# A change to a kernel

A Trainium2 kernel in raw Bass. Each change is traced through the code before it is run; then its result is given, and at the end why.

## The inputs

From the reference program:

~~~python
D_MODEL = 1024
BATCH = 1
SEQ = 512
DEPTH = 2
CHUNK = 64
N_MIXERS = 2
RWKV_HEAD = 64
RWKV_HEADS = D_MODEL // RWKV_HEAD
DECAY_LORA = 64
AAA_LORA = 64
MV_LORA = 32
GATE_LORA = 160
GN_EPS = 64e-5
CONV_WIDTH = 31
FFN_CONV_WIDTH = 3
D_FF = 2816
MEM_TOKENS = 256
XATTN_HEADS = 4
XATTN_HEAD_DIM = D_MODEL // XATTN_HEADS
NORM_EPS = 1e-6
LN_EPS = 1e-5
DEPTH_2 = 1
Q_BLOCK = 128
GLA_HEADS = 4
GLA_DK = 64
GLA_DV = 128
GLA_LOWRANK = 16
GLA_TAU = 16.0
FOX_HEADS = 8
FOX_HD = 64
CONV_W = 3
EPS = 1e-6
GLA_WIDTH = GLA_HEADS * GLA_DV
FOX_WIDTH = FOX_HEADS * FOX_HD
IN_SPLITS = (GLA_HEADS * GLA_DK, GLA_HEADS * GLA_DK, GLA_WIDTH, GLA_WIDTH, GLA_LOWRANK,
             FOX_WIDTH, FOX_WIDTH, FOX_WIDTH, FOX_HEADS, D_MODEL, D_MODEL)
IN_COLS = sum(IN_SPLITS)
IN_OFFSETS = tuple(int(v) for v in np.cumsum(IN_SPLITS)[:-1])
_drawn_inputs = setup_inputs
def setup_inputs(seed=0):
    out = dict(first_inputs(seed))
    for name, value in second_inputs(seed + 1).items():
        if name != "x":
            out[name + "_2"] = value
    return out
def setup_inputs(seed=0):
    import zlib
    import numpy as np
    out = dict(_drawn_inputs(seed))
    spreads = {}
    factors = {'mem_norm_g': 4.211,
     'norm_xattn_g': 6.365,
     'rwkv_w1': 2.908,
     'rwkv_w2': 2.832,
     'rwkv_ln_b': 3.326,
     'conv_b_in': 4.234,
     'conv_ln_b': 4.352,
     'conv_b_out': 2.736,
     'norm_mix_g_2': 3.566,
     'gla_alpha_b_2': 3.462,
     'gla_out_norm_g_2': 8.0,
     'fox_q_norm_g_2': 8.0,
     'fox_k_norm_g_2': 8.0,
     'gate_b_2': 3.801,
     'norm_ffn_g_2': 12.033,
     'conv_b_2': 16.646,
     'norm_final_g_2': 7.821}
    for name, (base, spread) in spreads.items():
        noise = np.random.default_rng([zlib.crc32(name.encode()), seed]).standard_normal(out[name].shape)
        drawn = base * np.exp(spread * noise) if base else spread * noise
        out[name] = __import__('jax').numpy.asarray(drawn.astype(out[name].dtype))
    for name, factor in factors.items():
        out[name] = (out[name] * factor).astype(out[name].dtype)
    return out
~~~

## The kernel

This version passes the check below. Parts that the changes do not touch are left out, as marked.

~~~python
from contextlib import ExitStack
import numpy as np
import concourse.bass as bass
from concourse import mybir
F32 = mybir.dt.float32
F32R = mybir.dt.float32r
ALU = mybir.AluOpType
ACT = mybir.ActivationFunctionType
AX = mybir.AxisListType
P = 128
D = 1024
KT = D // P
T = 512
# ... lines 14 to 18 left out
CH = 64
NCH = T // CH
CONVW = 31
# ... lines 22 to 92 left out
class Chain:
    def __init__(self, eng, sem):
        self.eng, self.sem, self.base, self.n, self.at = eng, sem, 0, 0, None
    def step(self, ins):
        ins.then_inc(self.sem, 1)
        self.n += 1
    def wait(self, back=0):
        v = self.base + self.n - back
        self.eng.wait_ge(self.sem, v if self.at is None else self.at + v)
    def enter(self, i, stride):
        self.base, self.n, self.at = self.base + self.n, 0, i * stride
    def leave(self, rounds, stride):
        assert self.n == stride, (self.n, stride)
        self.base, self.n, self.at = self.base + stride * rounds, 0, None
# ... lines 107 to 113 left out
    def norm(self, stage, split=True):
        n = KT if split else 0
        self.take(stage, sq=KT, rstd=1, split=n, val=n)
    def __call__(self, stage, what):
        return self.first[stage, what]
def build_program(nc, dram):
    plan = Plan()
# ... lines 121 to 132 left out
        plan.take(stage, tile=n)
# ... lines 134 to 173 left out
    with ctx:
# ... lines 175 to 177 left out
        def at(name, shape, dtype, offset):
            assert offset + size(shape) <= nc.sbuf_usable_end, (name, offset)
            return nc.alloc_sbuf_tensor_at(name, shape, dtype, offset=offset)
# ... lines 181 to 184 left out
        def sem(name):
            return ctx.enter_context(nc.semaphore(name))
# ... lines 187 to 192 left out
        acth = place("acth", [P, KT, T], F32R)
# ... lines 194 to 200 left out
        tmp = place("tmp", [P, 2, T])
        sq_at = cursor[0]
        sq = place("sq", [P, 2, T])
        rstd_at = cursor[0]
        rstd = place("rstd", [P, T])
        zone = cursor[0]
        ident, ones, blk64 = (common[:, j * P:(j + 1) * P] for j in range(3))
        b_eps, b_ln, b_gn, b_rn, b_q, b_eps2 = (eps[:, j:j + 1] for j in range(6))
        MU = {"r": 0, "w": 1, "k": 2, "v": 3, "a": 4, "g": 5}
# ... lines 210 to 215 left out
        seq = {n: place("seq_" + n, [P, 16, 4, CH]) for n in "wakr"}
        v_at = cursor[0]
        seq["v"] = place("seq_v", [P, 16, 4, CH])
        yx_at = cursor[0]
        mixl = {0: place("mixl", [P, KT, T], F32R), 1: actl}
        mixh = {0: at("mixh", [P, KT, T], F32R, v_at), 1: acth}
        bsel = at("bsel", [P, 4, P], F32, rstd_at)
        midh = at("midh", [P, T], F32R, sq_at)
        parts = at("parts", [P, KT, T], F32, v_at - 32768)
        gbuf = at("gbuf", [P, 2, T], F32, v_at - 16384)
        midl = at("midl", [P, T], F32R, sq_at + 2048)
        gmidh = place("gmidh", [P, 2, T], F32R)
        gmidl = place("gmidl", [P, 2, T], F32R)
        bonus = place("bonus", [8, 2, T])
        plast = place("plast", [P, 16, 4])
        selk = place("selk", [P, 4, 8])
        kk, cs = (at("prep_" + n, [P, 4, T], F32, xt_at + 8192 * j) for j, n in enumerate(("kk", "cs")))
        pp, pi, pt = (at("prep_" + n, [P, 2, T], F32, yx_at + 4096 * j) for j, n in enumerate(("pp", "pi", "pt")))
        room = [[act_at, act_at + 32768], [yx_at, yx_at + 16384], [xt_at, xt_at + 16384], [tmp_at, tmp_at + 10240]]
        def core(name, shape):
            r = next(r for r in room if r[0] + size(shape) <= r[1])
            r[0] += size(shape)
            return at("core_" + name, shape, F32, r[0] - size(shape))
# ... lines 239 to 245 left out
        c_core = core("consts", [P, CONST_COLS["c_core"]])
        BB, KB, VB = (core(n, [P, 4, P]) for n in ("bb", "kb", "vb"))
        XX, UU, SS = (core(n, [P, 4, P]) for n in ("x", "u", "s"))
        VT, AD, ND, T1, AO32, AO64 = (both(n, [P, 4, P]) for n in ("vt", "ad", "nd", "t1", "ao32", "ao64"))
        CC = both("c", [P, 4, CH])
# ... lines 251 to 258 stand in the diff
        vals = place("vals", [P, KT, MEM])
        vtok = place("vtok", [P, 2, D])
        delta1 = place("delta1", [P, 2, T])
        smax, snegm, ssum, srec = (place("soft_" + n, [P, 4, 4]) for n in ("max", "negm", "sum", "rec"))
        cursor[0] = zone + 32768
# ... lines 264 to 268 left out
        assert cursor[0] == yx_at
        cursor[0] = yx_at + 2048
# ... lines 271 to 273 left out
        headl = at("headl", [P, KT, T], F32R, zone + 32768)
        cursor[0] = zone
# ... lines 276 to 279 left out
        delta2 = at("delta2", [P, 2, T], F32, cu_at)
        acc_y, acc_x = (at("acc_" + n, [P, T], F32, cu_at + 8256 + 2048 * j) for j, n in enumerate("yx"))
        cursor[0] = zone + 49152
# ... lines 283 to 287 left out
        cursor[0] = zone + 24576
# ... lines 289 to 314 left out
        yh, yl = at("yh", [P, KT, T], F32R, zone), at("yl", [P, KT, T], F32R, zone + 16384)
        delta4 = at("delta4", [P, 2, T], F32, zone + 32768)
# ... lines 317 to 319 left out
        psum = ctx.enter_context(nc.psum_tensor("psum", [P, 8, T], F32))
        bank = [psum[:, i, :] for i in range(8)]
# ... lines 322 to 330 left out
        evacuated = sem("evacuated")
        omu_ready, h_ready, part_ready = sem("omu_ready"), sem("h_ready"), sem("part_ready")
        sq_ready, sq_used = sem("sq_ready"), sem("sq_used")
        rstd_ready = sem("rstd_ready")
        val_ready, hi_ready, lo_ready = sem("val_ready"), sem("hi_ready"), sem("lo_ready")
# ... lines 336 to 338 left out
        bsel_in, kss_ready, rn_ready, bsel_mm, kk_ready = (
            sem(n) for n in ("bsel_in", "kss_ready", "rn_ready", "bsel_mm", "kk_ready"))
        scan_ready, decay_ready = sem("scan_ready"), sem("decay_ready")
        bonus_mm = sem("bonus_mm")
        prep_done = sem("prep_done")
# ... lines 344 to 350 stand in the diff
        vt_mm, vt_ready = sem("vt_mm"), sem("vt_ready")
        sc_mm, smax_ready, p_exp, p_ready = sem("sc_mm"), sem("smax_ready"), sem("p_exp"), sem("p_ready")
        pt_mm, pt_v, pt_a = sem("pt_mm"), sem("pt_v"), sem("pt_a")
        conv_ready, gate_ready = sem("conv_ready"), sem("gate_ready")
        diag_ready, tap_mm, tap_ready = sem("diag_ready"), sem("tap_mm"), sem("tap_ready")
# ... lines 356 to 367 left out
        UC = SLOTS
        SC = 2
        def numbered(*names):
            return {n: 2 * j + 1 for j, n in enumerate(names)}
# ... lines 372 to 397 left out
        def _(pool):
            pool.sem_inc(split_done, UC)
            pool.memset(zero[:, :], 0.0).then_inc(zero_ready, 1)
            pool.wait_ge(zero_ready, 1)
            with pool.Fori(0, UNITS // SLOTS) as i:
                for s in range(SLOTS):
                    pool.wait_ge(units_used, i * SLOTS + s + 1)
                    pool.wait_ge(raw_in[s], i * 16 + 16)
                    pool.tensor_tensor(wh[:, s, :], raw[:, s, :],
                                       zero[:, :].to_broadcast([P, BLOCKS * P]), ALU.add).then_inc(split_hi, 1)
# ... lines 408 to 411 left out
        def _(pe):
            pe.sem_inc(units_used, UC)
            pe.sem_inc(sq_used, SC)
            pe.sem_inc(core_pe, NCPE)
            pe.sem_inc(bonus_mm, SC)
# ... lines 417 to 425 left out
            def part(stage, k):
                pe.wait_ge(lo_ready, plan(stage, "split") + k + 1 + SC)
# ... lines 428 to 627 left out
            def prepare(r, ahead, what, groups=(0, 1)):
# ... lines 629 to 631 left out
                for g in groups:
# ... lines 633 to 642 left out
                    for j, q in enumerate((2 * g, 2 * g + 1)):
# ... lines 644 to 663 left out
            for j in range(KT):
                u, t = UNIT0["g2"] + j // 4, plan("g2", "tile") + j
                part("gmid", 1)
                if j % 4 == 0:
                    split_unit(u)
                free_bank(t)
                for b in range(2):
# ... lines 671 to 696 stand in the diff
            def values_by_token(l):
                for mt in range(2):
                    for c in range(2):
                        for j in range(4):
                            ins = pe.transpose(bank[4 + 2 * mt + c][:, j * P:(j + 1) * P],
# ... lines 702 to 710 left out
            def attention(l):
# ... lines 712 to 718 left out
                dense(f"q{l}", f"norm_x{l}", acth, actl, units=4)
# ... lines 720 to 722 left out
                dense(f"q{l}", f"norm_x{l}", acth, actl, units=4, skip=4)
# ... lines 724 to 959 left out
        def _(act):
# ... lines 961 to 979 left out
            def mix_part(k, name):
                act.activation(parts[:, k, :], x(k), ACT.Identity,
                               scale=omu[:, bass.ds(k + MU[name] * KT, 1)]).then_inc(part_ready, 1)
            def high_part(stage, to, n=T, count=KT, before=None, then=None):
                g0, v0 = plan(stage, "split"), plan(stage, "val")
# ... lines 985 to 1005 left out
            def deltas(stage, buf, per, bias=None, skip=0, count=8):
                t0, x0 = plan(stage, "tile"), plan(stage, "x") + skip
                with act.Fori(0, count // 4) as i:
                    for s in range(4):
# ... lines 1010 to 1012 left out
                        act.activation(buf[:, s % 2, :], bank_of(t0 + s)[:, :], ACT.Identity,
                                       bias=bias(i * 4 + s) if bias else 0.0).then_inc(evacuated, 1)
            def deltas_normed(stage, buf, per, norm, gain=None, split=True, bias=None):
                t0, x0, sq0 = plan(stage, "tile"), plan(stage, "x"), plan(norm, "sq")
                g0, v0 = (plan(norm, "split"), plan(norm, "val")) if split else (0, 0)
                n = 2 if gain else 1
                with act.Fori(0, 2) as i:
                    for s in range(4):
# ... lines 1021 to 1023 left out
                        act.activation(buf[:, s % 2, :], bank_of(t0 + s)[:, :], ACT.Identity,
                                       bias=bias(i * 4 + s) if bias else 0.0).then_inc(evacuated, 1)
                        act.wait_ge(x_ready, i * 4 + (x0 + s + 1 + SC))
                        for j in range(n):
                            act.wait_ge(sq_used, i * (4 * n) + (sq0 + n * s + j + 1))
                            hold()
                            act.activation(sq[:, (n * s + j) % 2, :], x(i * 4 + s), ACT.Square,
                                           scale=pc(gain, i * 4 + s) if j else 1.0).then_inc(sq_ready, 1)
# ... lines 1032 to 1069 left out
            g0, v0 = plan("mixk", "split"), plan("mixk", "val")
            for n in range(4):
# ... lines 1072 to 1074 left out
                stage, bias, to, full = (("w2", "w0", "w", 2), ("a2", "a0", "a", 9))[n // 2]
                for j in range(4 * (n % 2), 4 * (n % 2) + 4):
# ... lines 1077 to 1080 left out
                    half, q = divmod(j, 4)
# ... lines 1082 to 1092 left out
            for s in range(4):
                for j in (2 * s, 2 * s + 1):
                    act.wait_ge(sq_used, plan("knorm", "sq") + j + 1)
                    act.activation(sq[:, j % 2, :].rearrange("p (c t) -> p c t", t=CH),
                                   seq["k"][:, 8 * (j // 4):8 * (j // 4) + 8, j % 4, :], ACT.Square,
                                   scale=pc("k_k", j)).then_inc(sq_ready, 1)
# ... lines 1099 to 1105 left out
            for p in range(4):
# ... lines 1107 to 1112 left out
                for j in (2 * p, 2 * p + 1):
# ... lines 1114 to 1117 left out
                    act.activation(w_, w_, ACT.Exp, scale=-RSQRT_E).then_inc(decay_ready, 1)
            act.wait_ge(prep_done, 4 + 1)
            act.dma_start(c_core[:, :], dram["c_core"]).then_inc(ccore_in, 16)
            act.sem_inc(core_a, NCA)
            def two(ap):
                return ap.rearrange("p (q t) -> p q t", q=2)
            def core_load(r, ahead):
# ... lines 1125 to 1133 left out
                act.activation(AR[c][:, :, P:192], seq["r"][:, it, :, :], ACT.Identity).then_inc(pro_a, 1)
# ... lines 1135 to 1145 left out
            def core_round(r, last=False):
# ... lines 1147 to 1181 left out
                for g in range(2):
                    pe_step("Y", g)
                    hold()
                    act.activation(seq["r"][:, index(r), 2 * g:2 * g + 2, :], two(bank[4 * g + 2][:, 0:P]),
# ... lines 1186 to 1200 left out
            act.dma_start(c_post[:, :, :], dram["c_post"].rearrange("p (k m) -> p k m", k=4)).then_inc(cpost_in, 16)
            for j in range(KT):
                if j % 4 == 3:
                    act.wait_ge(units_used, UNIT0["g2"] + j // 4 + 1 + UC)
                else:
                    act.wait_ge(tile_full, 16 + 3 * (j // 4) + j % 4)
# ... lines 1207 to 1233 stand in the diff
                rsqrt(stage, b_eps, MEM)
                high_part(stage, memh, MEM)
            deltas("o", delta0, 1, count=4)
            act.wait_ge(mem_in[0], 16)
            memory_norm(0)
            deltas("o", delta0, 1, skip=4, count=4)
            def evac(stage, to, func=ACT.Identity, n=T, count=None, skip=0, bias=None):
# ... lines 1241 to 1246 left out
            def stream_norm(l):
# ... lines 1248 to 1253 left out
                high_part(stage, acth)
# ... lines 1255 to 1265 left out
            def attention(l):
                def exps(h):
                    act.wait_ge(smax_ready, 4 * l + h + 1)
                    for tt in range(4):
                        ins = act.activation(prob[:, h % 2, tt, :],
                                             bank[4 + tt // 2][:, (tt % 2) * MEM:(tt % 2 + 1) * MEM], ACT.Exp,
                                             bias=snegm[:, h, tt:tt + 1], scale=1.0 / 16,
# ... lines 1273 to 1279 left out
                for h in range(4):
# ... lines 1281 to 1284 left out
                    for j in range(2 * h, 2 * h + 2):
# ... lines 1286 to 1288 left out
                        act.activation(tmp[:, (g0 + j) % 2, :], bank_of(t), ACT.Identity).then_inc(evacuated, 1)
                        act.wait_ge(evacuated, t + 1 + UC)
                        act.activation(headh[:, j, :], tmp[:, (g0 + j) % 2, :], ACT.Identity).then_inc(hi_ready, 1)
                deltas_normed(f"xo{l}", delta1, 1, f"norm_ffn{l}")
            def ffn(l):
                total_rms(f"norm_ffn{l}")
                up, c0 = f"up{l}", plan(f"up{l}", "conv")
                g0, v0 = plan(up, "split"), plan(up, "val")
                per = 2 if l < 2 else 1
                with act.Fori(0, FT // 2) as i:
# ... lines 1299 to 1302 left out
                    for s in range(2):
                        act.wait_ge(val_ready, i * 2 + (v0 + s + 1))
                        hold()
                        act.activation(hidh[:, i * 2 + s, :], tmp[:, (g0 + s) % 2, :],
                                       ACT.Identity).then_inc(hi_ready, 1)
# ... lines 1308 to 1311 left out
            def convolution():
                act.wait_ge(x_ready, plan("down0", "x") + KT + SC)
# ... lines 1314 to 1316 left out
                def gated(first, rounds):
                    u0, t0 = UNIT0["cin"] + 4 * first, plan("cin", "tile")
                    with act.Fori(0, rounds) as i:
                        for s in range(4):
# ... lines 1321 to 1323 left out
                            if s % 2:
                                ins = act.activation(glu[:, k, :], bank_of(t0 + s), ACT.Sigmoid,
                                                     bias=pc("conv_b_in", k + KT))
                            else:
                                ins = act.activation(gp[:, k, CONVW - 1:], bank_of(t0 + s), ACT.Identity,
                                                     bias=pc("conv_b_in", k))
# ... lines 1330 to 1334 left out
                def diagonals(k0):
                    for s in range(2):
                        for j in range(PETAPS):
                            ins = act.activation(diag[s][:, j, :], ident, ACT.Identity,
                                                 scale=pc("conv_dw", (k0 + s) * CONVW + j))
                        ins.then_inc(diag_ready, 1)
                def taps(k0):
                    for s in range(2):
                        act.wait_ge(tap_mm, k0 + s - 1)
                        act.activation(ub[:, k0 + s, :], bank[6 + s], ACT.Identity,
                                       bias=pc("conv_dw_b", k0 + s)).then_inc(tap_ready, 1)
# ... lines 1346 to 1359 left out
                with act.Fori(0, KT // 2) as i:
                    for s in range(2):
# ... lines 1362 to 1365 left out
                        chain.step(act.activation(tmp[:, (g0 + s) % 2, :], ub[:, i * 2 + s, :], ACT.Silu,
                                                  bias=pc("conv_ln_b", i * 2 + s)))
# ... lines 1368 to 1377 left out
            def hybrid():
# ... lines 1379 to 1417 left out
                def fox_rms(j):
# ... lines 1419 to 1423 left out
                    for s in range(2):
                        chain.wait(1 - s)
                        act.activation(frs[:, s, :], frs[:, s, :], ACT.Exp, bias=b_q if j < 4 else 0.0,
                                       scale=-0.5).then_inc(frs_ready, 1)
                def gla_square(h):
                    act.wait_ge(sq_used, plan("gla", "sq") + h + 1)
                    act.wait_ge(go_mm, h + 1)
                    act.activation(sq[:, h % 2, :], bank[6 + h % 2], ACT.Square).then_inc(sq_ready, 1)
                def gla_rms(h):
                    act.wait_ge(sq_used, plan("gla", "sq") + h + 1 + SC)
# ... lines 1434 to 1436 left out
                    chain.wait()
                    act.activation(frs[:, h % 2, :], frs[:, h % 2, :], ACT.Exp, scale=-0.5).then_inc(gla_scale, 1)
# ... lines 1439 to 1464 left out
                def fox_exps(h):
# ... lines 1466 to 1468 left out
                    for qt in range(4):
                        b, o = ((4, 0), (4, P), (5, 0), (6, 0))[qt]
                        n = (qt + 1) * P
                        ins = act.activation(fp[:, h % 2, FOX_OFF[qt]:FOX_OFF[qt] + n], bank[b][:, o:o + n], ACT.Exp,
                                             bias=fneg[:, h, qt:qt + 1], accum_out=fsum[:, h, qt:qt + 1])
# ... lines 1474 to 1477 left out
                for h in range(4):
                    act.activation(acth[:, h, :], gr[:, h, :], ACT.Identity).then_inc(hi_ready, 1)
                fox_exps(1)
                g0 = plan("fox", "split")
                for h in range(8):
# ... lines 1483 to 1490 left out
                    act.activation(tmp[r, (g0 + p) % 2, :], bank[3 + 4 * (h % 2)][r, :],
                                   ACT.Identity).then_inc(fo_a, 1)
                    if h % 2:
                        act.wait_ge(fo_a, h + 1)
                        act.activation(acth[:, 4 + p, :], tmp[:, (g0 + p) % 2, :], ACT.Identity).then_inc(hi_ready, 1)
                high_part("branch", yh)
                deltas_normed("out2", delta4, 1, "norm_ffn2")
            def last_norm():
                total_rms("last")
                for k in range(0, KT, 2):
                    act.wait_ge(x_ready, plan("last", "x") + k + 2 + SC)
# ... lines 1502 to 1510 left out
            ffn(2)
            last_norm()
        @block.vector
        def _(dve):
            dve.sem_inc(x_ready, SC)
# ... lines 1516 to 1522 stand in the diff
                return bank[t % 4]
            def lows(stage, h, l, i, n=T):
                g = plan(stage, "split")
                for s in range(2):
                    dve.wait_ge(hi_ready, i * 2 + (g + s + 1))
                    dve.tensor_tensor(l[:, i * 2 + s, 0:n], tmp[:, (g + s) % 2, 0:n],
                                      h[:, i * 2 + s, 0:n].bitcast(F32), sub).then_inc(lo_ready, 1)
            def normed(stage, source, gain, h=None, l=None, n=T):
                dve.wait_ge(rstd_ready, plan(stage, "rstd") + 1)
                with dve.Fori(0, KT // 2) as i:
                    for s in range(2):
                        dve.wait_ge(lo_ready, i * 2 + (plan(stage, "split") + s + 1))
                        dve.scalar_tensor_tensor(
                            out=tmp[:, (plan(stage, "split") + s) % 2, 0:n], in0=source(i * 2 + s),
                            scalar=gain(i * 2 + s), in1=rstd[:, 0:n], op0=mul, op1=mul).then_inc(val_ready, 1)
                    lows(stage, h or acth, l or actl, i, n)
            def residual(stage, buf, skip=0, count=KT):
                t0 = plan(stage, "tile") + skip
                with dve.Fori(0, count // 2) as i:
                    for s in range(2):
                        xk = xt[:, i * 2 + (skip + s), 1:T + 1]
                        dve.wait_ge(evacuated, i * 2 + (t0 + s + 1 + UC))
                        dve.tensor_tensor(xk, xk, buf[:, s, :], add).then_inc(x_ready, 1)
            def residual_normed(stage, buf, norm, gain, acc, col=0):
# ... lines 1547 to 1550 left out
                chain.wait()
                with dve.Fori(0, KT // 2) as i:
                    for s in range(2):
# ... lines 1554 to 1556 left out
                        dve.tensor_tensor(xk, xk, buf[:, s, :], add).then_inc(x_ready, 1)
                        dve.wait_ge(x_ready, i * 2 + (x0 + s + 1 + SC))
                        if gain:
                            dve.wait_ge(lo_ready, i * 2 + (g0 + s + 1))
                            dve.tensor_scalar(t_, xk, pc(gain[0], k + col), pc(gain[1], k) if n == 2 else None,
                                              mul, mul if n == 2 else ALU.bypass).then_inc(val_ready, 1)
                        for j, b in enumerate(acc):
                            dve.wait_ge(sq_ready, i * (2 * n) + (sq0 + n * s + j + 1))
                            dve.wait_ge(sq_used, i * (2 * n) + (sq0 + n * (s - 1) + j + 1 + SC))
                            dve.tensor_tensor(b[:, :], b[:, :], sq[:, (n * s + j) % 2, :], add).then_inc(sq_used, 1)
                        if gain:
                            dve.wait_ge(hi_ready, i * 2 + (g0 + s + 1))
                            dve.tensor_tensor(actl[:, k, :], t_, acth[:, k, :].bitcast(F32), sub).then_inc(lo_ready, 1)
# ... lines 1570 to 1575 left out
            dve.tensor_scalar(omu[:, 6 * KT:7 * KT], par[:, PCOL["k_a"]:PCOL["k_a"] + KT], -1.0, 1.0,
                              mul, add).then_inc(omu_ready, 1)
            chain.step(dve.memset(rstd[:, :], 0.0))
            chain.wait()
            for k in range(KT):
                dve.wait_ge(sq_ready, plan("norm0", "sq") + k + 1)
                dve.wait_ge(sq_used, plan("norm0", "sq") + k + SC)
                dve.tensor_tensor(rstd[:, :], rstd[:, :], sq[:, k % 2, :], add).then_inc(sq_used, 1)
# ... lines 1584 to 1590 left out
            def mix(m, name):
# ... lines 1592 to 1596 left out
                if name in "wagk":
                    with dve.Fori(0, KT // 2) as i:
                        for s in range(2):
# ... lines 1600 to 1602 left out
                            dve.scalar_tensor_tensor(out=tmp[:, (plan(stage, "split") + s) % 2, :], in0=xt[:, k, 0:T],
                                                     scalar=pc("mu", k + j * KT), in1=parts[:, k, :], op0=mul,
                                                     op1=add).then_inc(val_ready, 1)
                        lows(stage, mixh[m], mixl[m], i)
                    return
                with dve.Fori(0, KT // 2) as i:
                    chain.enter(i, 2)
                    for s in range(2):
                        k = i * 2 + s
                        dve.wait_ge(lo_ready, i * 2 + (plan(stage, "split") + s + 1))
                        chain.step(dve.tensor_scalar(tmp[:, (plan(stage, "split") + s) % 2, :],
                                                     xt[:, k, 1:T + 1],
                                                     omu[:, bass.ds(k + j * KT, 1)], None, mul))
                    for s in range(2):
                        k = i * 2 + s
                        t_ = tmp[:, (plan(stage, "split") + s) % 2, :]
                        chain.wait(1 - s)
                        dve.scalar_tensor_tensor(out=t_, in0=xt[:, k, 0:T], scalar=pc("mu", k + j * KT),
                                                 in1=t_, op0=mul, op1=add).then_inc(val_ready, 1)
# ... lines 1622 to 1627 left out
            dve.wait_ge(hi_ready, g + 1)
            dve.tensor_tensor(midl[:, :], tmp[:, g % 2, :], midh[:, :].bitcast(F32), sub).then_inc(lo_ready, 1)
            mix(1, "k")
            g = plan("gmid", "split")
            for j in range(2):
                dve.wait_ge(hi_ready, g + j + 1)
                dve.tensor_tensor(gmidl[:, j, :], gbuf[:, j, :], gmidh[:, j, :].bitcast(F32),
# ... lines 1635 to 1654 stand in the diff
                    chain.step(dve.tensor_scalar(chunks(pt[:, s, :]), A_, pc("k_a", k),
                                                 omu[:, k + 6 * KT:k + 6 * KT + 1], mul, add))
# ... lines 1657 to 1673 stand in the diff
                    W_, A_, K_, R_ = (seq_tile(n, half, q) for n in "wakr")
                    dve.wait_ge(decay_ready, k + 1)
                    chain.wait()
                    dve.tensor_tensor(R_, R_, chunks(pp[:, s, :]), mul)
                    dve.tensor_tensor(K_, K_, chunks(pi[:, s, :]), mul)
                    dve.tensor_tensor(A_, A_, chunks(pi[:, s, :]), mul)
                    dve.scalar_tensor_tensor(out=W_, in0=chunks(kk[:, k % 4, :]), scalar=-1.0, in1=W_,
                                             op0=mul, op1=mul)
# ... lines 1682 to 1687 stand in the diff
                if p < 3:
                    scans(p + 1)
                decays(p)
            dve.wait_ge(bonus_mm, KT + SC)
            dve.tensor_copy(bonus[0:8, :, :], psum[0:8, 6:8, :])
            dve.wait_ge(evacuated, plan("v", "tile") + 8 + UC)
# ... lines 1694 to 1699 left out
            dve.sem_inc(core_v, NCV)
# ... lines 1701 to 1704 left out
            def core_load(r, ahead):
# ... lines 1706 to 1709 left out
                for h in range(2):
                    p = slice(64 * h, 64 * h + 64)
                    dve.tensor_scalar(AR[c][p, :, p], seq["w"][p, it, :, :], 1.0, None, mul)
                    ins = dve.tensor_scalar(KB[p, :, p], seq["k"][p, it, :, :], 1.0, None, mul)
                ins.then_inc(pro_v, 1)
            def core_prepared(r, ahead, what, groups=(0, 1)):
                c = (parity(r) + ahead) % 2
                for g in groups:
                    b, q = bank[4 * g + 3], slice(2 * g, 2 * g + 2)
                    dve.wait_ge(pro_pe, count(r, NPPE, ahead * NPPE + PPE[what] + g))
                    if what == "AC":
# ... lines 1721 to 1723 left out
                        chain.wait()
                        dve.tensor_tensor(T1[c][:, q, :], ND[c][:, q, :], mask(ident, P), add).then_inc(pro_v, 1)
# ... lines 1726 to 1731 left out
            def core_round(r, last=False):
# ... lines 1733 to 1741 left out
                for g in range(2):
                    pe_step("M4", g)
                    act_done("M4", g)
                    dve.tensor_tensor(tt(g), two(bank[4 * g + n])[:, :, 0:P], T1[c][:, 2 * g:2 * g + 2, :],
                                      add).then_inc(core_v, 1)
                for g in range(2):
                    pe_step("M8", g)
                    act_done("M8", g)
                    dve.tensor_tensor(tt(g), two(bank[4 * g + c])[:, :, 0:P], tt(g), add).then_inc(core_v, 1)
# ... lines 1751 to 1754 left out
                for g in range(2):
                    pe_step("T4", g)
                    dve.tensor_tensor(tt(g), two(bank[4 * g + n][:, 0:256]), tt(g), add).then_inc(core_v, 1)
                more("AC", 1)
                more("N", 0)
                for g in range(2):
                    pe_step("TZ", g)
                    z = two(bank[4 * g + c])
                    dve.tensor_tensor(tt(g), z[:, :, 0:P], tt(g), add)
                    t_ = TZ[:, 2 * g:2 * g + 2, 0:P]
                    dve.tensor_tensor(t_, z[:, :, P:256], t_, add).then_inc(core_v, 1)
# ... lines 1766 to 1768 left out
                for g in range(2):
                    pe_step("T64", g)
                    dve.tensor_tensor(tt(g), two(bank[4 * g + c][:, 0:256]), tt(g), add).then_inc(core_v, 1)
                for g in range(2):
                    pe_step("Y", g)
                    s_ = SS[:, 2 * g:2 * g + 2, :]
                    chain.step(dve.tensor_tensor(s_, two(bank[4 * g + c][:, 0:256]), s_, add))
                    chain.wait()
# ... lines 1777 to 1781 left out
                core_prepared(0, 0, what)
            with dve.Fori(0, 7) as i:
                chain.enter(i, 8)
                core_round((i, 0))
                core_round((i, 1))
# ... lines 1787 to 1820 stand in the diff
                dve.wait_ge(mem_in[l], 16)
                normed(f"norm_mem{l}", lambda k: mem[:, k, :], lambda k: pc("mem_norm_g", k), memh, meml, MEM)
            residual("o", delta0, count=4)
            memory_norm(0)
            residual("o", delta0, skip=4, count=4)
            def attention(l):
                normed(f"norm_x{l}", x, lambda k: pc("norm_xattn_g", k + l * KT))
                def soft_max(h):
                    dve.wait_ge(sc_mm, 4 * l + h + 1)
                    chain.step(dve.tensor_reduce(smax[:, h, :], psum[:, 4:6, :].rearrange(
                        "p b (a m) -> p (b a) m", m=MEM), AX.X, ALU.max))
                    chain.wait()
                    dve.tensor_scalar(snegm[:, h, :], smax[:, h, :], -1.0 / 16, None, mul).then_inc(smax_ready, 1)
                def head_lows(h):
                    for j in range(2 * h, 2 * h + 2):
                        dve.wait_ge(hi_ready, g0 + j + 1)
                        dve.tensor_tensor(headl[:, j, :], tmp[:, (g0 + j) % 2, :], headh[:, j, :].bitcast(F32),
                                          sub).then_inc(lo_ready, 1)
# ... lines 1839 to 1841 left out
                for h in range(4):
# ... lines 1843 to 1845 left out
                    chain.wait()
# ... lines 1847 to 1857 left out
            def ffn(l):
# ... lines 1859 to 1861 left out
                g0, v0 = plan(f"up{l}", "split"), plan(f"up{l}", "val")
                dve.wait_ge(rstd_ready, plan(f"norm_ffn{l}", "rstd") + 1)
                def scaled(i, s):
# ... lines 1865 to 1867 left out
                    else:
                        dve.wait_ge(val_ready, i * 2 + (v0 - 1 + s // 2))
# ... lines 1870 to 1873 left out
                with dve.Fori(0, FT // 2) as i:
# ... lines 1875 to 1881 left out
                    for s in range(4):
                        col = (i * 2 + s // 2) * 3 + ((s % 2) * FT * 3 + l * 2 * FT * 3)
                        to = (cv if s % 2 else cg)[:, s // 2, :]
                        chain.wait(3)
                        chain.step(dve.scalar_tensor_tensor(out=to, in0=cu[:, s, 1:T + 1], scalar=pc("ffn_dw", col + 1),
                                                            in1=to, op0=mul, op1=add))
                    for s in range(4):
                        col = (i * 2 + s // 2) * 3 + ((s % 2) * FT * 3 + l * 2 * FT * 3)
                        to = (cv if s % 2 else cg)[:, s // 2, :]
                        chain.wait(3 - s)
                        dve.scalar_tensor_tensor(out=to, in0=cu[:, s, 0:T], scalar=pc("ffn_dw", col),
                                                 in1=to, op0=mul, op1=add).then_inc(conv_ready, 1)
                    for s in range(2):
# ... lines 1895 to 1897 left out
                        dve.tensor_tensor(tmp[:, (g0 + s) % 2, :], sg[:, s, :], cv[:, s, :], mul).then_inc(val_ready, 1)
                    lows(f"up{l}", hidh, hidl, i)
                    chain.leave(FT // 2, 8)
                if l == 1:
                    residual_normed("down1", delta2, "norm_h", ["final_norm_g", "norm_mix_g_2"], [acc_x, acc_y])
                    dve.wait_ge(sq_used, plan("norm_h", "sq") + 2 * KT + SC)
                    dve.scalar_tensor_tensor(out=acc_y[:, :], in0=acc_x[:, :], scalar=EPS, in1=acc_y[:, :],
                                             op0=mul, op1=add).then_inc(acc_ready, 1)
                else:
                    residual_normed("down0", delta2, "norm_conv", None, [rstd])
            def convolution():
                normed("norm_conv", x, lambda k: pc("norm_mix_g", k + KT))
                chain.step(dve.memset(gp[:, :, 0:CONVW - 1], 0.0))
                chain.wait()
# ... lines 1912 to 2105 left out
            def ffn2(scaled):
                t0, v0, g0 = plan("up2", "tile"), plan("up2", "val"), plan("up2", "split")
# ... lines 2108 to 2233 left out
~~~

## The check

Each version is built for the chip and then run in the instruction-level simulator with its race detector on. The run must end, and the outputs must be finite and agree with the reference within bounds. A version can fail by a data race, a semaphore race, a deadlock, NaN or inf, wrong values, a read of memory that it has not written, or a refusal by the build. The simulator fills memory that was never written with NaN and refuses most reads of bytes that still belong to an earlier tile. The race detector takes semaphore waits and drains, with what follows from them, as order. Queue order serves between TensorE's matmuls and transposes, except in the row-tile case below; on another engine it does not order a compute instruction's write after an earlier compute instruction's read, whatever the distance. It also counts as data races, when nothing orders them, two engines on one PSUM bank and 32-partition quadrant, reads included; two matmuls from different row tiles of one tiling mode into one bank and quadrant; and two Pool instructions in which different Q7 cores both read or both write the same 16 partitions, the cores being counted from each operand's start partition. A wait on an engine's compute instruction covers its earlier compute instructions. Most reads of SBUF or PSUM bytes last written under another tensor's name are refused, padding included.

## Change 1, to the kernel above

~~~diff
--- before.py
+++ after.py
@@ -251,8 +251,8 @@
         m_ac = c_core[:, 0:192]
         m_n16, m_a16, m_a32, m_a64 = (c_core[:, 192 + j * P:192 + (j + 1) * P] for j in range(4))
         c_post = at("c_post", [P, 4, P], F32, yx_at)
-        yc, bv = (at("post_" + n, [P, 4, T], F32, zone + 8192 * j) for j, n in enumerate(("yc", "bv")))
-        grs, delta0 = (at(n, [P, 2, T], F32, yx_at + 10240 + 4096 * j) for j, n in enumerate(("grs", "delta0")))
+        grs = at("grs", [P, KT, T], F32, zone)
+        delta0 = at("delta0", [P, 2, T], F32, yx_at + 10240)
         g_all = at("g_all", [P, KT, T], F32, zone + 16384)
         cursor[0] = zone
         keys = place("keys", [P, KT, MEM])
@@ -344,7 +344,8 @@
         core_clear = sem("core_clear")
         core_pe, core_v, core_a = sem("core_pe"), sem("core_v"), sem("core_a")
         pro_pe, pro_v, pro_a = sem("pro_pe"), sem("pro_v"), sem("pro_a")
-        mean_pe, var_pe, post_v, post_sq, post_a = (sem(n) for n in ("mean_pe", "var_pe", "post_v", "post_sq", "post_a"))
+        mean_pe, var_pe, post_v, post_sq, post_ln, post_a = (
+            sem(n) for n in ("mean_pe", "var_pe", "post_v", "post_sq", "post_ln", "post_a"))
         act_held, pe_held = sem("act_held"), sem("pe_held")
         out_in = sem("out_in")
         mem_in = [sem("mem_in0"), sem("mem_in1")]
@@ -671,26 +672,23 @@
                     mm_ = product(bank[t % 4][:, :], u % SLOTS, 2 * (j % 4) + b, gmidh[:, b, :], gmidl[:, b, :],
                                   b == 0, b == 1)
                 mm_.then_inc(units_used if j % 4 == 3 else tile_full, 1)
-            def means(k):
-                for s in range(2):
-                    if k:
-                        pe.wait_ge(post_v, k + s - 1 + SC)
-                    half, q = divmod(k + s, 4)
-                    pe.matmul(bank[s][:, :], blk64, seq["r"][:, 8 * half:8 * half + 8, q, :], start=True, stop=True)
-                    pe.matmul(bank[6 + s][:, :], c_post[0:8, q, :], bonus[0:8, half, :],
-                              start=True, stop=True).then_inc(mean_pe, 1)
             pe.wait_ge(cpost_in, 16)
             pe.wait_ge(evacuated, plan("g2", "tile") + 8 + UC)
-            means(0)
-            for k in range(0, KT, 2):
-                if k + 2 < KT:
-                    means(k + 2)
-                for s in range(2):
-                    pe.wait_ge(post_sq, k + s + 1)
-                    if k:
-                        pe.wait_ge(post_a, k + s - 1)
-                    pe.matmul(bank[4 + s][:, :], blk64, sq[:, s, :], start=True, stop=True).then_inc(var_pe, 1)
-            pe.wait_ge(post_a, KT)
+            for k in range(KT + 2):
+                if k < KT:
+                    half, q = divmod(k, 4)
+                    if k >= 2:
+                        pe.wait_ge(post_v, k - 1)
+                    pe.matmul(bank[k % 2][:, :], blk64, seq["r"][:, 8 * half:8 * half + 8, q, :], start=True, stop=True)
+                    pe.matmul(bank[6 + k % 2][:, :], c_post[0:8, q, :], bonus[0:8, half, :],
+                              start=True, stop=True).then_inc(mean_pe, 1)
+                if k >= 2:
+                    n = k - 2
+                    pe.wait_ge(post_sq, n + 1)
+                    if n >= 4:
+                        pe.wait_ge(post_ln, n - 3)
+                    pe.matmul(bank[2 + n % 4][:, :], blk64, sq[:, n % 2, :], start=True, stop=True).then_inc(var_pe, 1)
+            pe.wait_ge(post_ln, KT)
             dense("o", "post", acth, actl, units=4)
             norm_sum("norm_mem0", MEM)
             dense("o", "post", acth, actl, units=4, skip=4)
@@ -1207,27 +1205,26 @@
                 act.activation(g_all[:, j, :], bank_of(plan("g2", "tile") + j)[:, :],
                                ACT.Identity).then_inc(evacuated, 1)
             g0, v0 = plan("post", "split"), plan("post", "val")
-            def post_high(k):
-                for s in range(2):
-                    act.wait_ge(val_ready, v0 + k + s + 1)
-                    act.activation(acth[:, k + s, :], tmp[:, (g0 + s) % 2, :], ACT.Identity).then_inc(hi_ready, 1)
-            def post_square(k):
-                for s in range(2):
-                    act.wait_ge(post_v, k + s + 1 + SC)
-                    if k:
-                        act.wait_ge(var_pe, k + s - 1)
-                    act.activation(sq[:, s, :], yc[:, (k + s) % 4, :], ACT.Square).then_inc(post_sq, 1)
-            post_square(0)
-            for k in range(0, KT, 2):
-                if k + 2 < KT:
-                    post_square(k + 2)
-                for s in range(2):
-                    act.wait_ge(var_pe, k + s + 1)
-                    chain.step(act.activation(grs[:, s, :], bank[4 + s][:, :], ACT.Ln, bias=b_gn, scale=1.0 / CH))
-                for s in range(2):
-                    chain.wait(1 - s)
-                    act.activation(grs[:, s, :], grs[:, s, :], ACT.Exp, scale=-0.5).then_inc(post_a, 1)
-                post_high(k)
+            def post_ln_(k):
+                act.wait_ge(var_pe, k + 1)
+                act.activation(grs[:, k, :], bank[2 + k % 4][:, :], ACT.Ln, bias=b_gn, scale=1.0 / CH).then_inc(post_ln, 1)
+            for k in range(KT):
+                half, q = divmod(k, 4)
+                act.wait_ge(post_v, k + 1)
+                if k >= 2:
+                    act.wait_ge(var_pe, k - 1)
+                act.activation(sq[:, k % 2, :].rearrange("p (c t) -> p c t", t=CH),
+                               seq["r"][:, 8 * half:8 * half + 8, q, :], ACT.Square).then_inc(post_sq, 1)
+                if k >= 2:
+                    post_ln_(k - 2)
+            post_ln_(KT - 2)
+            post_ln_(KT - 1)
+            for k in range(KT):
+                act.wait_ge(post_ln, k + 1)
+                act.activation(grs[:, k, :], grs[:, k, :], ACT.Exp, scale=-0.5).then_inc(post_a, 1)
+            for k in range(KT):
+                act.wait_ge(val_ready, v0 + k + 1)
+                act.activation(acth[:, k, :], tmp[:, (g0 + k) % 2, :], ACT.Identity).then_inc(hi_ready, 1)
             def memory_norm(l):
                 stage = f"norm_mem{l}"
                 square(stage, lambda k: mem[:, k, :], MEM)
@@ -1516,7 +1513,6 @@
             dve.sem_inc(lo_ready, SC)
             dve.sem_inc(prep_done, 1)
             dve.sem_inc(conv_ready, UC)
-            dve.sem_inc(post_v, SC)
             chain = Chain(dve, dve_chain)
             mul, add, sub = ALU.mult, ALU.add, ALU.subtract
             def bank_of(t):
@@ -1635,20 +1631,26 @@
                                   sub).then_inc(lo_ready, 1)
             mix(0, "r")
             mix(1, "v")
-            dve.wait_ge(sq_used, plan("knorm", "sq") + KT + SC)
-            dve.tensor_scalar(bonus[0:8, :, :], psum[0:8, 4:6, :], 2.0 ** 20, 1e-24 * 2.0 ** 20, mul,
-                              ALU.max).then_inc(kss_ready, 1)
             def seq_tile(name, half, q):
                 return seq[name][:, 8 * half:8 * half + 8, q, :]
             def chunks(ap):
                 return ap.rearrange("p (c t) -> p c t", t=CH)
+            def cumulate(k):
+                half, q = divmod(k, 4)
+                c_, W_ = cs[:, k % 4, :], seq_tile("w", half, q)
+                for c in range(NCH):
+                    ins = dve.tensor_tensor_scan(c_[:, c * CH:(c + 1) * CH], ones[:, 0:CH],
+                                                 seq["w"][:, 8 * half + c, q, :], 0.0, mul, add)
+                chain.step(ins)
+                chain.wait()
+                chain.step(dve.tensor_tensor(W_, chunks(c_), W_, sub))
             def scans(p):
                 if p >= 2:
                     dve.wait_ge(prep_done, p)
                 for k in (2 * p, 2 * p + 1):
                     s, (half, q) = k % 2, divmod(k, 4)
                     W_, A_, K_, R_ = (seq_tile(n, half, q) for n in "wakr")
-                    k_, c_ = kk[:, k % 4, :], cs[:, k % 4, :]
+                    k_ = kk[:, k % 4, :]
                     dve.wait_ge(bsel_mm, k + 1)
                     dve.scalar_tensor_tensor(out=chunks(k_), in0=K_, scalar=pc("k_k", k), in1=chunks(bank[4 + s]),
                                              op0=mul, op1=mul).then_inc(kk_ready, 1)
@@ -1657,17 +1659,13 @@
                     chain.wait()
                     dve.wait_ge(kk_ready, k + 1)
                     chain.step(dve.tensor_tensor(K_, K_, chunks(pt[:, s, :]), mul))
-                    for c in range(NCH):
-                        ins = dve.tensor_tensor_scan(c_[:, c * CH:(c + 1) * CH], ones[:, 0:CH],
-                                                     seq["w"][:, 8 * half + c, q, :], 0.0, mul, add)
-                    chain.step(ins)
+                    if p >= 2:
+                        cumulate(k)
                     dve.wait_ge(bonus_mm, k + 1)
-                    chain.wait(1)
+                    chain.wait()
                     chain.step(dve.scalar_tensor_tensor(out=chunks(sq[:, s, :]), in0=R_, scalar=pc("r_k", k),
                                                         in1=K_, op0=mul, op1=mul))
-                    chain.step(dve.tensor_tensor(A_, chunks(k_), A_, mul))
-                    chain.wait(1)
-                    dve.tensor_tensor(W_, chunks(c_), W_, sub).then_inc(scan_ready, 1)
+                    dve.tensor_tensor(A_, chunks(k_), A_, mul).then_inc(scan_ready, 1)
             def decays(p):
                 for k in (2 * p, 2 * p + 1):
                     s, (half, q) = k % 2, divmod(k, 4)
@@ -1682,6 +1680,12 @@
                     ins = dve.tensor_scalar(plast[:, 8 * half:8 * half + 7, q],
                                             chunks(pp[:, s, :])[:, 0:7, CH - 1], 1.0, None, mul)
                 ins.then_inc(prep_done, 1)
+            dve.wait_ge(evacuated, plan("w2", "tile") + 8 + UC)
+            for k in range(4):
+                cumulate(k)
+            dve.wait_ge(sq_used, plan("knorm", "sq") + KT + SC)
+            dve.tensor_scalar(bonus[0:8, :, :], psum[0:8, 4:6, :], 2.0 ** 20, 1e-24 * 2.0 ** 20, mul,
+                              ALU.max).then_inc(kss_ready, 1)
             dve.wait_ge(evacuated, plan("r", "tile") + 8 + UC)
             scans(0)
             for p in range(4):
@@ -1787,34 +1791,28 @@
                 chain.leave(7, 8)
             core_round(14)
             core_round(15, last=True)
-            def post_center(k):
-                for s in range(2):
-                    half, q = divmod(k + s, 4)
-                    dve.wait_ge(mean_pe, k + s + 1)
-                    dve.scalar_tensor_tensor(out=chunks(yc[:, (k + s) % 4, :]), in0=chunks(bank[s]), scalar=-1.0 / CH,
-                                             in1=seq["r"][:, 8 * half:8 * half + 8, q, :], op0=mul, op1=add)
-                    dve.tensor_tensor(chunks(bv[:, (k + s) % 4, :]), chunks(bank[6 + s]),
-                                      seq["v"][:, 8 * half:8 * half + 8, q, :], mul).then_inc(post_v, 1)
+            for k in range(KT):
+                y_, v_ = (seq_tile(n, k // 4, k % 4) for n in "rv")
+                dve.wait_ge(mean_pe, k + 1)
+                dve.scalar_tensor_tensor(out=y_, in0=chunks(bank[k % 2]), scalar=-1.0 / CH, in1=y_, op0=mul, op1=add)
+                dve.tensor_tensor(v_, chunks(bank[6 + k % 2]), v_, mul).then_inc(post_v, 1)
             dve.wait_ge(evacuated, plan("g2", "tile") + 8 + UC)
-            post_center(0)
+            dve.wait_ge(post_v, KT)
             for k in range(0, KT, 2):
-                if k + 2 < KT:
-                    post_center(k + 2)
-                y_ = [yc[:, (k + s) % 4, :] for s in range(2)]
+                y_, v_ = ([seq_tile(n, k // 4, (k + s) % 4) for s in range(2)] for n in "rv")
                 for s in range(2):
                     dve.wait_ge(post_a, k + s + 1)
                     chain.step(dve.scalar_tensor_tensor(out=y_[s], in0=y_[s], scalar=pc("ln_g", k + s),
-                                                        in1=grs[:, s, :], op0=mul, op1=mul))
+                                                        in1=chunks(grs[:, k + s, :]), op0=mul, op1=mul))
                 for s in range(2):
                     chain.wait(1)
-                    dve.wait_ge(post_v, k + s + 1 + SC)
                     chain.step(dve.scalar_tensor_tensor(out=y_[s], in0=y_[s], scalar=pc("ln_b", k + s),
-                                                        in1=bv[:, (k + s) % 4, :], op0=add, op1=add))
+                                                        in1=v_[s], op0=add, op1=add))
                 for s in range(2):
                     chain.wait(1 - s)
                     dve.wait_ge(lo_ready, plan("post", "split") + k + s + 1)
-                    dve.tensor_tensor(tmp[:, (plan("post", "split") + s) % 2, :], y_[s],
-                                      g_all[:, k + s, :], mul).then_inc(val_ready, 1)
+                    dve.tensor_tensor(chunks(tmp[:, (plan("post", "split") + s) % 2, :]), y_[s],
+                                      chunks(g_all[:, k + s, :]), mul).then_inc(val_ready, 1)
                 lows("post", acth, actl, k // 2)
             dve.wait_ge(xagain_in, 16)
             def memory_norm(l):
~~~

### Trace

1. Hunks in order.
- Layout: `yc`, `bv` go. `grs` becomes [P, KT, T] (16384 bytes) at `zone`. `delta0` moves from `yx_at + 14336` to `yx_at + 10240`.
- Semaphores: `post_ln` is added.
- PE: one software-pipelined loop, k = 0..9. Means use banks k%2 and 6+k%2, variances banks 2+n%4.
- ACT: squares from `seq["r"]`, then Ln, then Exp, then high parts.
- DVE: `post_v` loses its initial SC.
- Prep: `cumulate(k)` is split from `scans`. k = 0..3 run before `kss_ready`, k = 4..7 inside `scans`.
- DVE post: centering and bonus are written in place in `seq["r"]` and `seq["v"]`.

2. Layout. Old `yc` and `bv` filled `zone`..`zone+16384`, exactly the new `grs` range. `g_all` starts at `zone + 16384`, so nothing overlaps. `delta0` takes 4096 bytes from `yx_at + 10240`, where the old `grs` lay. `c_post` ends at `yx_at + 2048`. The placements at lines 271-273 are left out, so their use of those bytes cannot be checked. All bytes of `grs` are written by Ln under that name before Exp reads them.

3. Could Ln overwrite live `seq["w"]` bytes? Ln(0) waits `var_pe` 1. PE issued that after `post_sq` 1, ACT issued that after `post_v` 1, and DVE reaches that only after its core rounds. DVE and PE work from the core is therefore behind the write.

4. PE waits, by hand. k=0: mean 0 into banks 0 and 6. k=1: banks 1 and 7. k=2: `post_v` >= 1, so DVE has read banks 0 and 6; mean 2; then n=0 waits `post_sq` 1 and writes bank 2. k=3: `post_v` >= 2, banks 1 and 7; n=1 to bank 3. k=6: `post_v` >= 5; n=4 waits `post_ln` 1 and reuses bank 2 after Ln(0). k=9: n=7 waits `post_sq` 8 and `post_ln` 4 and reuses bank 5 after Ln(3). Banks 0-3 were freed of g2 by the `evacuated` wait; the first writes of 0, 1, 6, 7 stand where `means(0)` had them. Banks 4 and 5 are first written at n=2,3, behind `post_sq` 3 and 4, hence behind DVE's and ACT's core reads.

5. Does removing the SC credit break a count? DVE gives `post_v` k+1 after tile k. ACT waits k+1 for tile k, PE waits k-1 for tile k-2, and DVE waits KT = 8. All printed uses drop SC consistently. Left-out lines might use the semaphore, but none is shown.

6. Deadlock? ACT k=2 needs `post_v` 3 and `var_pe` 1. DVE tile 2 needs `mean_pe` 3, which PE gives before waiting at n=0 for `post_sq` 1; ACT k=0 has already supplied that. PE at n=4 needs Ln(0), which ACT issues at k=2. ACT k=7 needs `var_pe` 6, given at PE k=7, where `post_ln` >= 2 comes from ACT k=3. At the end Ln(6) and Ln(7) need `var_pe` 7 and 8, which need `post_ln` 3 and 4, given at ACT k=4 and 5. No cycle forms.

7. `sq` slots. The square of tile k waits `var_pe` k-1, meaning var(k-2) has read slot k%2. The [P,8,64] source matches the rearranged 512-element destination. The core tensors that share the tmp area are behind `post_v`.

8. In-place `seq["r"]`. PE reads tile k before the matmul that raises `mean_pe`, and TensorE completes matmuls in program order. DVE waits `mean_pe` k+1 before writing. ACT's square reads after `post_v` k+1, which covers the centering before it. The next write of y_ waits `post_a` k+s+1; the Exp behind that count follows all eight squares on ACT. Both the reads and the writes are ordered.

9. In-place `seq["v"]`. Core readers on ACT precede g2 evacuation and PE's `mean_pe`. The later read of v_ has `dve.wait_ge(post_v, KT)`. The bonus product has one PSUM input and one SBUF input, which is legal.

10. DVE final chain, first pair: steps A0=1, A1=2. `chain.wait(1)` gives 1, B0=3; then `chain.wait(1)` gives 2, B1=4. Then waits 3 and 4 before the `g_all` products. Each read has its producer. tmp reuse waits `lo_ready`, whose initial SC gives tile k+s-2. ACT's (g0+k)%2 equals DVE's (g0+s)%2 because DVE's k is even.

11. Grs: Exp(k) reads after `post_ln` k+1. DVE reads slot k+s after `post_a`. No slot is reused. PE's `post_ln` KT wait protects banks 2 and 3 before "o"; banks 0 and 1 are protected because "o" needs `lo_ready`, which lies after all DVE post reads.

12. Early `cumulate`. `cs` lies at `xt_at + 8192` over xt. Can a mix still read xt? DVE queue order does not order its own write after its read. In `mix(1, "v")` each xt read raises `val_ready`; ACT waits for it before `hi_ready`; `lows` waits `hi_ready`. The tail at 1622-1627 is left out, but `lo_ready` accounting for "v" requires that lows run. ACT reads xt for `parts` only in w, a, g and k, each behind `part_ready` already consumed. That closes the overlap as far as the printed lines go.

13. W source: the new wait is `evacuated` w2 + 8 + UC, matching eight w tiles. The ACT writes of `seq["w"]` are in left-out lines 1077-1092; whether the increment rides on the last write cannot be seen. ACT evacuates w2 before the knorm squares, so waiting for it ahead of `kss_ready` makes no cycle.

14. Inside `cumulate`, the last scan is a step, `chain.wait()` covers all eight, then W_ = cs - W is written. For k>=4 the slot k%4 is behind `prep_done` >= p: with its initial 1, p=2 demands `decays(0)`, which followed ACT's reads of cs 0 and 1.

15. `scan_ready` now rides on the A_ product. k_ is covered by `kk_ready`, and the earlier A_ read by `chain.wait()` before K_. A wait on it covers the earlier `sq` and W_ writes. `decays` waits `decay_ready`, behind `scan_ready`, before touching A_. In `scans`, `chain.wait()` before the sq product covers K_; the sq slot has `bonus_mm` k+1 with SC credit.

16. Weighing: the arithmetic is unchanged and every printed count closes. The riskiest new access is the early `cs` write over xt, closed by `dve.wait_ge(hi_ready, ...)` in `lows`; the next is in-place r, closed by `mean_pe` and `post_a`. What remains is unseen uses of `post_v`, the bytes at `yx_at + 10240` and the w evacuation. The forecast is a pass.

Verdict before the run: it passes the check (chance of passing: 84 in 100).

### Result

The version passed the check.

## Why change 1 passed

A near version failed with a data race:

~~~text
PsumBankConflict: PSUM bank conflict (core 0): DVE READ(psum) and the earlier PE WRITE(psum) both use PSUM bank 0, partitions 0-31, and nothing orders them: the earlier instruction is PE instruction #2590 and engine DVE is only synchronized with PE instructions through #2587.
Prior Instruction I-2024 :  PE Matmult wait:S[post_v]>=1 out=[dt.float32@psum_set:[[4096, 128], [1, 512]]] in=[dt.float32@seq_r_66_set+128:[[4096, 128], [256, 8], [1, 64]], dt.float32@common_56_set+256:[[384, 128], [1, 128]]] start_tensor_calc=True stop_tensor_calc=True tile_size=(128, 128) tile_position=(0, 0) 
[cut]
~~~

From that version to this one:

~~~diff
--- before.py
+++ after.py
@@ -1514,5 +1514,4 @@
             dve.sem_inc(prep_done, 1)
             dve.sem_inc(conv_ready, UC)
-            dve.sem_inc(post_v, SC)
             chain = Chain(dve, dve_chain)
             mul, add, sub = ALU.mult, ALU.add, ALU.subtract
~~~

The change could most easily have broken at the reuse of banks 0, 1, 6 and 7. PE issues mean k behind `pe.wait_ge(post_v, k - 1)`, and DVE raises `post_v` once per tile, after reading `bank[k % 2]` and `bank[6 + k % 2]`. For k=2 the wait is 1. Starting from zero, 1 means that DVE has finished tile 0, so banks 0 and 6 are free. This holds only because `dve.sem_inc(post_v, SC)` is gone.

The near version kept that line. With `SC = 2` the semaphore already stands at 2 before any tile, so the waits of 1 and 2 (k=2 and k=3) order nothing, and each later wait is two tiles short. Its message names this pair: a PE matmul on `seq_r` with `wait:S[post_v]>=1`, which is k=2, and a DVE read of bank 0 with DVE synchronized only through PE instruction #2587, not #2590. The read is likely tile 0's centering, `in0=chunks(bank[k % 2])`.

The deciding rule is in the check's text and the message: two engines on one bank and quadrant must be ordered. The PSUM page of the Trainium skill gives the same hazard on trn2 as `PSUM_COLLISION`. The arithmetic of the credit comes from the code.

The trace in hindsight. The forecast was right. Step 5 decided it: without the credit, all printed `post_v` waits count completed tiles from zero; step 4 applied this to the banks. Their numbers recount correctly.

Step 12 is false in "each xt read raises `val_ready`". In `mix(1, "v")` the read of `xt[:, k, 1:T + 1]` is a `chain.step` and raises `dve_chain`; `chain.wait(1 - s)` orders it before the second operation, which raises `val_ready`. The overlap still closes.

Steps 2, 12 and 13 rested partly on left-out lines: the bytes near `yx_at + 10240`, the tail of `mix`, and the increment after the `seq["w"]` writes. Step 11 also leaned on the unprinted `dense`. The pass settles these doubts for the simulator only.

To carry over. When a loop's waits are rewritten from credited to plain counts, check that the semaphore's initial `sem_inc` goes too, by working out what the first wait before a PSUM bank's reuse proves.
